# A change to a kernel

A Trainium2 kernel in raw Bass. Each change is traced through the code before it is run; then its result is given, and at the end why.

## The inputs

From the reference program:

~~~python
D_MODEL = 1024
BATCH = 1
SEQ = 1024
DEPTH = 1
N_META = 16
CHUNK = 128
HGRN_HEADS = 4
HGRN_HEAD_DIM = 128
HGRN_WIDTH = HGRN_HEADS * HGRN_HEAD_DIM
CONV_GROUPS = 4
CONV_WIDTH_CH = 512
CONV_K = 3
MIX_WIDTH = HGRN_WIDTH + CONV_WIDTH_CH
IN_PROJ_WIDTH = 4 * HGRN_WIDTH + 3 * CONV_WIDTH_CH
N_EXPERTS = 64
TOP_K = 8
EXPERT_FF = 256
SHARED_FF = 256
ROUTED_SCALE = 2.5
EXPERT_BLOCK = 128
EPS = 1e-6
kernel_name = 'hymba_hgrn2_shortconv_moe'
_drawn_inputs = setup_inputs
def setup_inputs(seed: int = 0) -> dict:
    key = jax.random.key(seed)
    ks = jax.random.split(key, 20)
    nrm = jax.random.normal
    return {
        'x': nrm(ks[0], (BATCH, SEQ, D_MODEL), jnp.float32),
        'meta_tokens': nrm(ks[1], (N_META, D_MODEL), jnp.float32),
        'norm_mix_g': 1.0 + 0.02 * nrm(ks[2], (DEPTH, D_MODEL), jnp.float32),
        'w_in': nrm(ks[3], (DEPTH, D_MODEL, IN_PROJ_WIDTH), jnp.float32) * D_MODEL ** -0.5,
        'lb_table': 0.5 * nrm(ks[4], (DEPTH + 1, HGRN_WIDTH), jnp.float32),
        'hgrn_norm_g': 1.0 + 0.02 * nrm(ks[5], (DEPTH, HGRN_WIDTH), jnp.float32),
        'conv_w': nrm(ks[6], (DEPTH, CONV_K, CONV_WIDTH_CH), jnp.float32) * CONV_K ** -0.5,
        'conv_norm_g': 1.0 + 0.02 * nrm(ks[7], (DEPTH, CONV_WIDTH_CH), jnp.float32),
        'w_out': nrm(ks[8], (DEPTH, MIX_WIDTH, D_MODEL), jnp.float32) * MIX_WIDTH ** -0.5,
        'norm_ffn_g': 1.0 + 0.02 * nrm(ks[9], (DEPTH, D_MODEL), jnp.float32),
        'w_router': nrm(ks[10], (DEPTH, D_MODEL, N_EXPERTS), jnp.float32) * D_MODEL ** -0.5,
        'router_bias': 0.01 * nrm(ks[11], (DEPTH, N_EXPERTS), jnp.float32),
        'w_gate_e': nrm(ks[12], (DEPTH, N_EXPERTS, D_MODEL, EXPERT_FF), jnp.float32) * D_MODEL ** -0.5,
        'w_up_e': nrm(ks[13], (DEPTH, N_EXPERTS, D_MODEL, EXPERT_FF), jnp.float32) * D_MODEL ** -0.5,
        'w_down_e': nrm(ks[14], (DEPTH, N_EXPERTS, EXPERT_FF, D_MODEL), jnp.float32) * EXPERT_FF ** -0.5,
        'w_gate_s': nrm(ks[15], (DEPTH, D_MODEL, SHARED_FF), jnp.float32) * D_MODEL ** -0.5,
        'w_up_s': nrm(ks[16], (DEPTH, D_MODEL, SHARED_FF), jnp.float32) * D_MODEL ** -0.5,
        'w_down_s': nrm(ks[17], (DEPTH, SHARED_FF, D_MODEL), jnp.float32) * SHARED_FF ** -0.5,
        'norm_final_g': 1.0 + 0.02 * nrm(ks[18], (D_MODEL,), jnp.float32),
    }
def setup_inputs(seed=0):
    import zlib
    import numpy as np
    out = dict(_drawn_inputs(seed))
    spreads = {}
    factors = {}
    for name, (base, spread) in spreads.items():
        noise = np.random.default_rng([zlib.crc32(name.encode()), seed]).standard_normal(out[name].shape)
        drawn = base * np.exp(spread * noise) if base else spread * noise
        out[name] = __import__('jax').numpy.asarray(drawn.astype(out[name].dtype))
    for name, factor in factors.items():
        out[name] = (out[name] * factor).astype(out[name].dtype)
    return out
~~~

## The kernel

This version passes the check below. Parts that the changes do not touch are left out, as marked.

~~~python
import concourse.bass as bass
from concourse import mybir
from contextlib import ExitStack
F32 = mybir.dt.float32
F32R = mybir.dt.float32r
I32 = mybir.dt.int32
ALU = mybir.AluOpType
ACT = mybir.ActivationFunctionType
P = 128
D = 1024
KT = D // P
T = 1024
TT = T // P
META = 16
ALL = META + T
HEADS = 4
HW = HEADS * P
E_N = 64
# ... lines 19 to 22 left out
CAP = 160
CAP1 = CAP - P
QUARTERS = P // CAP1
DQ = D // QUARTERS
ITEMS = E_N + (T * TOPK) // CAP + 3
PAIRS = ITEMS // 2
MORE = -(-T // CAP) - 1
CHUNKS = MORE + 1
TABLE_ROWS = E_N * CHUNKS + 1
# ... lines 32 to 34 left out
class Chain:
    def __init__(self, engine, sem):
        self.engine, self.sem, self.base, self.k = engine, sem, 0, 0
    def __call__(self, ins):
        ins.then_inc(self.sem, 1)
# ... lines 40 to 43 left out
        self.steps, self.base, self.k = steps, i * steps + self.start, 0
    def leave(self, turns):
        assert self.k == self.steps, (self.k, self.steps)
        self.base, self.k = self.start + turns * self.steps, 0
def bcast(ap, n):
    return ap.rearrange("p (a o) -> p a o", o=1).to_broadcast([ap.shape[0], ap.shape[1], n])
def shared(nc, tensors):
    with ExitStack() as ctx:
        return [ctx.enter_context(nc.sbuf_tensor(name, shape, F32R)) for name, shape in tensors]
def setup(nc, ctx, ins, K):
    def sb(name, shape, dt=F32):
        return ctx.enter_context(nc.sbuf_tensor(name, shape, dt))
    K.ident = sb("ident", [P, P])
    K.ones = sb("ones", [P, P])
    K.tab = sb("tables", [P, 4 * ITEMS + PAIRS])
    K.idx = [K.tab[:, k * ITEMS:(k + 1) * ITEMS].bitcast(I32) for k in range(2)]
    K.gate = [K.tab[:, (2 + k) * ITEMS:(3 + k) * ITEMS] for k in range(2)]
    K.rest = K.tab[:, 4 * ITEMS:4 * ITEMS + PAIRS].bitcast(I32)
    K.expert = sb("expert", [1, ITEMS], I32)
    K.pairs = sb("pairs", [1, 1], I32)
    K.eps = sb("eps", [P, 1])
    (K.WF,) = shared(nc, (("wf_parts", [P, 4, D]),))
    K.wi = sb("wi", [P, KT, HW])
    slots = K.wi[:, :, :].rearrange("p t n -> p (t n)")
    K.slot = [slots[:, i * D:i * D + D] for i in range(4)]
    (K.WQ,) = shared(nc, (("wq_parts", [P, 6, D]),))
    K.place = sb("place", [P, 2 * 3 * KT * FF])
# ... lines 71 to 77 stand in the diff
        return ctx_out.enter_context(nc.sbuf_tensor(name, shape, dt))
    (WI0,) = shared(nc, (("wi_high", [P, KT, HW]),))
    K.G = keep("G", [P, HEADS, T])
    (WI1,) = shared(nc, (("wi_low", [P, KT, HW]),))
    K.QO = keep("QO", [P, HEADS, T])
    K.V = K.place[:, 0:HEADS * ALL].rearrange("p (c t) -> p c t", t=ALL)
    K.ng = keep("ng", [P, 2, HEADS])
    with ExitStack() as ctx:
        def sb(name, shape, dt=F32):
            return ctx.enter_context(nc.sbuf_tensor(name, shape, dt))
        def ps(name, shape):
            return ctx.enter_context(nc.psum_tensor(name, shape, F32))
        sem = lambda n: ctx.enter_context(nc.semaphore(n))
        VT = sb("VT", [P, TT, HW])
        VM = K.tab[0:META, 0:HW]
        FP = K.G[:, :, :].rearrange("p h t -> p (h t)").rearrange("p (c h t) -> p c h t", c=TT, h=HEADS)
        FM = sb("FM", [P, HEADS, META])
        xt = K.place[:, 0:(TT + 1) * D].rearrange("p (j n) -> p j n", n=D)
        junk = K.place[:, (TT + 1) * D:(TT + 2) * D]
        xs = [K.place[:, (TT + 2 + i) * D:(TT + 3 + i) * D] for i in range(2)]
        (XP,) = shared(nc, (("xn_parts", [P, 2, D]),))
        XN = sb("xn", [P, 2, D])
        xn = [XN[:, i, :].rearrange("p (t n) -> p t n", t=KT) for i in range(2)]
        XM = sb("xm_parts", [P, 2, KT, META], F32R)
# ... lines 102 to 120 left out
        B = K.place[:, (HEADS + 1) * ALL:(HEADS + 1) * ALL + T]
        names = ("Z", "EZ", "SG", "KK", "BB", "QS", "QE", "DK", "KE", "KTS", "VC", "ST", "SCT")
        used = (HEADS + 1) * ALL + T
# ... lines 124 to 134 left out
        LF = Z
        DD, WW = ([spare[:, 2 * D + HW * (2 * k + i):2 * D + HW * (2 * k + i + 1)].rearrange("p (h t) -> p h t", h=HEADS)
                   for i in range(2)] for k in range(2))
        blast = sb("blast", [P, HEADS])
        oml, lb = lbw[:, 3, :], lbw[:, 2, :]
        bank = [ps(f"bank{i}", [P, 512]) for i in range(2)]
        bankm = ps("bankm", [P, 512])
        sc = [ps(f"sc{i}", [P, HEADS * P]) for i in range(2)]
        kt_ps, o_ps, st_ps = ps("kt_ps", [P, HEADS, P]), ps("o_ps", [P, HEADS, P]), ps("st_ps", [P, HEADS, P])
        pt = [s[:, :].rearrange("p (a n) -> p a n", a=4) for s in sc] + [kt_ps, o_ps]
        s_x = [sem(f"x_in{j}") for j in range(4)]
        s_m, s_wi = sem("meta_and_gmix_in"), sem("wi_in")
        s_c0, s_c = sem("consts_cleared"), sem("consts_set")
        s_ss, s_rt, s_rs = sem("squares_summed"), sem("root"), sem("rstd_ready")
        s_xs, s_tr = sem("x_scaled"), sem("x_transposed")
        s_ev, s_hi, s_lo = sem("xT_stored"), sem("xT_high"), sem("xT_low")
        s_w = [sem(f"w_in{i}") for i in range(4)]
        s_mm, s_out = sem("projected"), sem("projection_stored")
        s_cst0, s_cst = sem("masks_cleared"), sem("masks_set")
        s_d, s_t = sem("dve_steps"), sem("turns")
        s_vec, s_conv = sem("vectors_in"), sem("conv_steps")
        s_lbx, s_lbe = sem("lb_shifted"), sem("lb_exp")
        s_wsh, s_wsl = sem("w_high"), sem("w_low")
        s_pw, s_ph, s_pl = [sem(f"late_w_in{i}") for i in range(2)], sem("late_w_high"), sem("late_w_low")
# ... lines 159 to 164 stand in the diff
        s_kq = sem("kq_ready")
        s_o, s_oev, s_st, s_stk = sem("o_ready"), sem("o_stored"), sem("state_term"), sem("state_kept")
        block = ctx.enter_context(nc.Block())
        order = [TT] + list(range(TT))
        L1, L2 = HEADS, TT
        V_GROUPS = TT + 1
        NI = KT // 2
        FQ = V_GROUPS + 5 * L1
        LATE = 4 * HEADS
        CONV = 22
        WI_AT = 2
        def rows_of(c):
            return META if order[c] == TT else P
        @block.sync
        def _(sp):
            def load_x(j):
                if j >= 4:
                    sp.wait_ge(s_x[j - 4], 16)
                sp.dma_start(xt[:, j, :], x[:, j, :]).then_inc(s_x[j % 4], 16)
            sp.dma_start(xt[0:META, TT, :], ins["meta_tokens"]).then_inc(s_m, 16)
            sp.dma_start(gmix[:, :], ins["norm_mix_g"].rearrange("l (p t) -> p (l t)", t=KT)).then_inc(s_m, 16)
            load_x(0)
            load_x(1)
            sp.dma_start(K.wi[:, :, :], w_in[:, :, COL_I:COL_I + HW]).then_inc(s_wi, 16)
            for j in range(2, TT):
                load_x(j)
            for s, col in ((0, COL_F), (1, COL_Q)):
                sp.dma_start(wbuf[s], w_in[:, :, col:col + P]).then_inc(s_w[s], 16)
            sp.dma_start(cw[:, :, :].rearrange("p k h -> p (k h)"), ins["conv_w"].rearrange("l k (h p) -> p (l k h)", p=P),
                         allow_slow_non_contiguous=True).then_inc(s_vec, 16)
            for k, name in enumerate(("hgrn_norm_g", "conv_norm_g")):
                sp.dma_start(K.ng[:, k, :], ins[name].rearrange("l (h p) -> p (l h)", p=P),
                             allow_slow_non_contiguous=True).then_inc(s_vec, 16)
            sp.wait_ge(s_tr, TT + 1)
            sp.dma_start(lbt[:, :, :], ins["lb_table"].rearrange("l (h p) -> p l h", p=P),
                         allow_slow_non_contiguous=True).then_inc(s_vec, 16)
            with sp.Fori(1, L1) as i:
                for s, col in ((0, COL_F), (1, COL_Q)):
# ... lines 203 to 208 stand in the diff
            pool.memset(K.ones[:, :], 1.0).then_inc(s_c, 1)
            pool.memset(K.eps[:, :], EPS).then_inc(s_c, 1)
            pool.wait_ge(s_c0, 1)
            pool.affine_select(out=K.ident[:, :], in_=K.ident[:, :], compare_op=ALU.not_equal, fill=1.0,
                               base=0, pattern=[[-1, P]], channel_multiplier=1).then_inc(s_c, 1)
            pool.memset(restart[:, :, :], 1.0).then_inc(s_cst0, 1)
            pool.memset(masks[:, :, :], 1).then_inc(s_cst0, 1)
            pool.wait_ge(s_cst0, 2)
            pool.memset(restart[:, :, 0:1], 0.0).then_inc(s_cst, 1)
            for l, half in enumerate(LEVELS):
                n = 64 // half
                m = masks[:, l, :].rearrange("p (h b r) -> p h b r", h=HEADS, r=half)
                pool.affine_select(out=m, in_=m, compare_op=ALU.is_ge, fill=0.0, base=0,
                                   pattern=[[0, HEADS], [-2 * half, n], [0, half]], channel_multiplier=1).then_inc(s_cst0, 1)
                pool.wait_ge(s_cst0, 3 + l)
                pool.affine_select(out=m, in_=m, compare_op=ALU.is_ge, fill=0.0, base=half - 1,
                                   pattern=[[0, HEADS], [2 * half, n], [0, half]], channel_multiplier=-1).then_inc(s_cst, 1)
            pool.wait_ge(s_tr, TT + 1)
            def load_late(h, k):
                col = (COL_CV, COL_CV + HW, COL_GB + HW, COL_GB)[k]
                pool.dma_start(raws[k % 2].rearrange("p (t n) -> p t n", t=KT), w_in[:, :, bass.ds(h * P + col, P)]).then_inc(s_pw[k % 2], 16)
            for k in range(2):
                load_late(0, k)
            def store_late(h, k):
                pool.wait_ge(s_pl, h * 4 + (k + 1))
# ... lines 234 to 239 stand in the diff
                    load_late(h + k // 2, (k + 2) % 4)
            def load_parts(h, k):
                pool.wait_ge(s_ps[k % 2], 16 * (2 * h + k // 2 + 1))
                pool.wait_ge(s_mm, FQ + 10 * h + (-2, 0, 3, 6)[k])
                to = (K.WF[:, 0:2, :], WLO[:, :, :])[k % 2]
                pool.dma_start(to, parts_d[:, h * 4 + k, :, :]).then_inc(s_w[2 + k % 2], 16)
            for k in range(4):
                store_late(HEADS - 1, k)
                if k < 2:
                    load_late(HEADS - 1, k + 2)
                else:
                    load_parts(0, k - 2)
            pool.sem_inc(s_conv, CONV)
            pool.wait_ge(s_vec, 64)
            step = Chain(pool, s_conv)
            step.base = CONV
            for h in range(HEADS):
                stored = FQ + 10 * h
                V = K.V[:, h, :]
                y = V[:, META:ALL]
                half = T // 2
                load_parts(h, 2)
                for k in range(2):
                    pool.wait_ge(s_out, stored + 5 + k)
# ... lines 264 to 284 left out
        def _(pe):
# ... lines 286 to 289 left out
            def turned(c):
# ... lines 291 to 294 left out
                rows = xs[c % 2][0:n, :].rearrange("p (k t) -> p t k", t=KT)
# ... lines 296 to 298 left out
            def values(j):
                pe.wait_ge(s_lo, TT + 1 if j == TT else j + 2)
# ... lines 301 to 322 left out
            pe.wait_ge(s_c, 3)
# ... lines 324 to 422 left out
        def _(act):
            def root(c):
# ... lines 425 to 431 left out
                act.activation(junk[0:n, :], xt[0:n, j, :], ACT.Square,
# ... lines 433 to 458 left out
            act.wait_ge(s_c, 3)
            root(0)
            for c in range(TT + 1):
# ... lines 462 to 467 left out
                act.activation(xs[c % 2][0:n, :], xt[0:n, j, :], ACT.Copy, scale=rstd[0:n, j:j + 1]).then_inc(s_xs, 1)
# ... lines 469 to 538 left out
            def turn(h, r, ahead):
# ... lines 540 to 565 left out
                store(base, at + 2, C[:, META + 512:ALL] if r == 0 else B[:, 512:T], bank[1][:, :])
# ... lines 567 to 579 left out
                else:
                    store(base, 4, K.G[:, bass.ds(h, 1), 512:T], bank[1][:, :])
# ... lines 582 to 594 left out
        def _(dve):
# ... lines 596 to 601 left out
            def low(c):
# ... lines 603 to 606 left out
                tt(out, xn[c % 2][:, :, 0:n], h.bitcast(F32), ALU.subtract).then_inc(s_lo, 1)
# ... lines 608 to 617 left out
            for c in range(TT + 1):
# ... lines 619 to 624 left out
                if c >= 2:
                    dve.wait_ge(s_lo, c - 1)
# ... lines 627 to 652 left out
            for k in range(2):
                late_low(L1 - 1, k)
            def clamp(n, src):
                step(ts(Z[:, :, 0:n], src, Z_LOW, None, ALU.max))
                dve.sem_inc(s_zz, 1)
            def sigmoid(heads, n, turn):
                dve.wait_ge(s_ez, turn * 2)
                dve.sem_inc(s_t, 1)
                step(nc.vector.reciprocal(SG[:, heads, 0:n], SG[:, heads, 0:n]))
            def gate(n):
                dve.sem_inc(s_fv, 1)
                step(tt(EZ[:, :, 0:n], EZ[:, :, 0:n], SG[:, :, 0:n], ALU.mult))
            def sums(n, turn):
                step(tt(KK[:, :, 0:n], EZ[:, :, 0:n], bcast(oml, n), ALU.mult))
                dve.wait_ge(s_lf, turn)
                for h in range(HEADS) if n < P else ():
                    last = nc.vector.tensor_tensor_scan(BB[:, h, 0:n], restart[:, h, 0:n], LF[:, h, 0:n], 0.0, ALU.mult, ALU.add)
                if n == P:
                    last = nc.vector.tensor_tensor_scan(BB[:, :, :].rearrange("p h t -> p (h t)"),
                                                        restart[:, :, :].rearrange("p h t -> p (h t)"),
                                                        LF[:, :, :].rearrange("p h t -> p (h t)"), 0.0, ALU.mult, ALU.add)
                step(last)
            def end_log(n):
                step(tt(DK[:, :, 0:n], BB[:, :, n - 1:n].to_broadcast([P, HEADS, n]), BB[:, :, 0:n], ALU.subtract))
                dve.sem_inc(s_de, 1)
            dve.wait_ge(s_out, FQ - 2)
            dve.wait_ge(s_cst, 1 + len(LEVELS))
            clamp(META, FM[:, :, :])
            sigmoid(slice(0, HEADS), META, 1)
            gate(META)
            sums(META, 1)
            end_log(META)
            dve.wait_ge(s_ee, 1)
            step(tt(KE[:, :, 0:META], KK[:, :, 0:META], DK[:, :, 0:META], ALU.mult))
            dve.sem_inc(s_ke, 1)
            clamp(P, FP[:, 0, :, :])
            sigmoid(slice(0, HEADS), P, 2)
            gate(P)
            for k in range(2, 4):
                late_low(L1 - 1, k)
            dve.wait_ge(s_st, 1)
            step(nc.vector.tensor_copy(ST[:, :, :], st_ps[:, :, :]))
            dve.sem_inc(s_stk, 1)
            dve.sem_inc(s_oev, 1)
            dve.sem_inc(s_p, 1)
            sums(P, 2)
            dve.sem_inc(s_kq, 1)
            def halves(x, half):
                v = x.rearrange("p h (b z r) -> p (h b) z r", z=2, r=half)
                return v[:, :, 0, :], v[:, :, 1, :]
            def turn(i, ahead):
                NL = len(LEVELS)
                def logs(l):
                    half = LEVELS[l]
# ... lines 707 to 770 left out
def phase_out_route(nc, ins, K, xn2_d, acc_d, tbl_d):
    w_out = ins["w_out"].rearrange("l (c p) n -> p (l c) n", p=P)
    x = ins["x"].rearrange("b (j p) n -> p (b j) n", p=P)
    G, YC = K.G, K.V[:, :, META:ALL]
    with ExitStack() as ctx:
        def sb(name, shape, dt=F32):
            return ctx.enter_context(nc.sbuf_tensor(name, shape, dt))
        def ps(name, shape):
            return ctx.enter_context(nc.psum_tensor(name, shape, F32))
        sem = lambda n: ctx.enter_context(nc.semaphore(n))
        wo = sb("wo", [P, KT, D])
        wds = K.SW[:, 4 * D:6 * D].rearrange("p (f n) -> p f n", f=2)
        gffn = K.SW[:, 6 * D:7 * D]
        H = [K.SW[:, 7 * D:8 * D], sb("H1", [P, D])[:, :]] + K.slot
        NH = len(H)
        wgs, wus = (K.SW[:, 2 * k * D:2 * (k + 1) * D].rearrange("p (t f) -> p t f", t=KT) for k in range(2))
        work = K.place[:, HEADS * ALL:2 * HEADS * ALL]
        R = [work[:, i * D:i * D + D].rearrange("p (h t) -> p h t", h=2 * HEADS) for i in range(2)]
        X2 = [work[:, (2 + i) * D:(3 + i) * D] for i in range(2)]
        sg = [K.place[:, 2 * HEADS * ALL + i * HW:2 * HEADS * ALL + i * HW + HW].rearrange("p (h t) -> p h t", h=HEADS)
              for i in range(2)]
        junk = K.place[:, 2 * HEADS * ALL + 2 * D:2 * HEADS * ALL + 3 * D]
        tail = K.place[:, 2 * HEADS * ALL + 3 * D:]
        wr = tail[:, 0:KT * E_N].rearrange("p (t n) -> p t n", t=KT)
        bias = tail[:, KT * E_N:(KT + 1) * E_N]
        sh = sb("sh", [P, 2 * TT])
        SC, BI, RE, MK, MS, GT, T1, SL, trash = (sb(n, [P, E_N]) for n in ("SC", "BI", "RE", "MK", "MS", "GT", "T1", "SL", "trash"))
        e0 = sb("e0", [P, E_N])
        m8, s8 = sb("m8", [P, TOPK]), sb("s8", [P, TOPK])
        gs = sb("gs", [P, 1])
# ... lines 801 to 807 stand in the diff
        quarter, side, lowi, rowc, pidx = (sb(n, [P, 1]) for n in ("quarter", "side", "lowi", "rowc", "pidx"))
        rowi = sb("rowi", [ITEMS, 1], I32)
        twos = tail[0:1, (KT + 1) * E_N:(KT + 1) * E_N + 32]
        late = wo[:, 0:2, :].rearrange("p c n -> p (c n)")
        tbl = late[0:ITEMS, 0:2 * CAP].rearrange("i (c w) -> i c w", w=2)
        tbx = late[0:ITEMS, 320:320 + 2 * P].rearrange("i (k a c) -> i k a c", k=2, c=CAP1)
        tbq = late[0:ITEMS, 640:640 + 4 * CAP1].rearrange("i (h q c) -> i h q c", h=2, q=2)
        cnt, ext, inc, le, zero = (late[:, 768 + k * E_N:768 + (k + 1) * E_N] for k in range(5))
        tex, base, rw, exf = (late[:, 1152 + 16 * k:1152 + 16 * k + 1] for k in range(4))
        pr, tj = late[0:1, 1216:1217], late[0:1, 1232:1264]
        ms = [ps(f"ms{i}", [P, HEADS, P]) for i in range(2)]
        op = [ps(f"op{k}", [P, 512]) for k in range(2)]
        td = [ps(f"td{i}", [P, 4, P]) for i in range(2)]
# ... lines 821 to 828 stand in the diff
        s_sq, s_ms, s_rt = sem("squares"), sem("mean_squares"), sem("roots")
        s_y, s_op, s_h2 = sem("mixed"), sem("out_projected"), sem("residual_added")
        s_s2, s_r2, s_x2 = sem("squares_summed2"), sem("root2"), sem("xn2_ready")
        s_t2, s_e2 = sem("xn2_turned"), sem("xn2_kept")
        s_xw = [sem(f"xn2_written{i}") for i in range(2)]
        s_lg, s_sc, s_mk, s_ga, s_rk, s_sl = (sem(n) for n in ("logits", "scores_r", "chosen", "gates_r", "ranks", "ranks_read"))
        s_pay, s_sca, s_ti = sem("payload"), sem("table_scattered"), sem("table_in")
        s_gu, s_sg, s_hs, s_yd, s_a, s_ao = (sem(n) for n in ("shared_gate_up", "sig_shared", "hidden_shared", "shared_out",
                                                             "acc_tile", "acc_written"))
        s_all, s_ct, s_row, s_er = sem("all_chosen"), sem("counted"), sem("item_rows"), sem("experts_row")
        s_tx, s_tp, s_pre = sem("rest_repeated"), sem("table_turned"), sem("first_weights_in")
        s_d = sem("dve_steps2")
        block = ctx.enter_context(nc.Block())
        xn2v = xn2_d[0:T, :].rearrange("(j p) n -> p j n", p=P)
        accv = acc_d[0:T, :].rearrange("(j p) n -> p j n", p=P)
        tbl_rows = tbl_d.rearrange("(i c) w -> i (c w)", c=CAP)
        N_SET = 6
        LAG = 3
        SLOT_TILES = (2, 3, 4)
        def gu_of(j):
            return ms[0] if j == TT - 2 else gub
        @block.sync
        def _(sp):
            for k in range(2):
                sp.dma_start(wo[:, :, 512 * k:512 * k + 512], w_out[:, :, 512 * k:512 * k + 512]).then_inc(s_wo[k], 16)
            sp.dma_start(H[0], x[:, 0, :]).then_inc(s_h[0], 16)
            sp.dma_start(gffn[:, :], ins["norm_ffn_g"].to_broadcast([P, D])).then_inc(s_c, 16)
            sp.dma_start(wr, ins["w_router"].rearrange("l (p t) n -> p (l t) n", t=KT)).then_inc(s_w, 16)
            sp.dma_start(bias, ins["router_bias"].to_broadcast([P, E_N])).then_inc(s_w, 16)
            for j in range(1, NH):
                sp.dma_start(H[j], x[:, j, :]).then_inc(s_h[j], 16)
# ... lines 860 to 874 stand in the diff
            for j in range(TT):
                if j >= 5:
                    write_acc(j - 5)
                    if j - 5 + NH < TT:
                        sp.wait_ge(s_ao, 16 * (j - 4))
                        sp.dma_start(H[j - 5], x[:, j - 5 + NH, :]).then_inc(s_h[j - 5], 16)
                sp.wait_ge(s_x2, j + 1)
                sp.dma_start(xn2v[:, j, :], X2[j % 2]).then_inc(s_xw[j % 2], 16)
            for k in range(2):
                sp.wait_ge(s_xw[k], 16 * (TT // 2))
            sp.wait_ge(s_t2, TT)
            for e in range(2):
                for k, src in enumerate(expert_weights(ins)[:3 - e]):
                    sp.dma_start(K.WR[e][k][:, :].rearrange("p (o t f) -> p o t f", o=1, t=src.shape[2]), src[:, e:e + 1, :, :]) \
                        .then_inc(s_pre, 16)
            for j in range(TT - 5, TT):
                write_acc(j)
            sp.wait_ge(s_ao, 16 * (TT - len(SLOT_TILES)))
# ... lines 893 to 901 stand in the diff
            pool.iota(rowc[:, :], [[0, 1]], base=0, channel_multiplier=CHUNKS, allow_small_or_imprecise_dtypes=True).then_inc(s_k0, 1)
            pool.iota(e0[:, :], [[CHUNKS * CAP, E_N]], base=1, channel_multiplier=0, allow_small_or_imprecise_dtypes=True).then_inc(s_k, 1)
            pool.iota(pidx[:, :], [[0, 1]], base=-E_N, channel_multiplier=1, allow_small_or_imprecise_dtypes=True).then_inc(s_k, 1)
            pool.iota(twos, [[2, 32]], base=1, channel_multiplier=0, allow_small_or_imprecise_dtypes=True).then_inc(s_k, 1)
            pool.iota(pay[:, :, :, 0], [[P, TT], [0, TOPK]], base=0, channel_multiplier=1,
                      allow_small_or_imprecise_dtypes=True).then_inc(s_k, 1)
            pool.wait_ge(s_k0, 4)
            pool.affine_select(out=before[:, :], in_=before[:, :], compare_op=ALU.is_gt, fill=0.0,
                               base=0, pattern=[[1, P]], channel_multiplier=-1).then_inc(s_k, 1)
            pool.affine_select(out=pairsel[:, :], in_=pairsel[:, :], compare_op=ALU.is_ge, fill=0.0,
                               base=0, pattern=[[-2, PAIRS]], channel_multiplier=1).then_inc(s_k0, 1)
# ... lines 913 to 919 stand in the diff
                    pool.indirect_dma_start(tbl_d, bass.IndirectOffsetOnAxis(ap=si[:, j * TOPK + k:j * TOPK + k + 1], axis=0),
                                            pay[:, j, k, :], None).then_inc(s_sca, 16)
            pool.wait_ge(s_row, 1)
            pool.wait_ge(s_sca, 16 * TT * TOPK)
            pool.indirect_dma_start(tbl.rearrange("i c w -> i (c w)"), None, tbl_rows,
                                    bass.IndirectOffsetOnAxis(ap=rowi[:, :], axis=0)).then_inc(s_ti, 16)
            pool.wait_ge(s_ag, 16 * len(SLOT_TILES))
            pool.wait_ge(s_ix, 1)
            pool.indirect_dma_start(K.slot[0], None, xn2_d, bass.IndirectOffsetOnAxis(ap=K.idx[0][:, 0:1], axis=0)) \
                .then_inc(K.s_g[0], 16)
            pool.indirect_dma_start(K.slot[2][:, 0:D // 2], None, xn2_d.rearrange("r (h n) -> (r h) n", h=2), bass.IndirectOffsetOnAxis(ap=K.rest[:, 0:1], axis=0)) \
                .then_inc(K.s_gr, 16)
            pool.indirect_dma_start(K.slot[1], None, xn2_d, bass.IndirectOffsetOnAxis(ap=K.idx[0][:, 1:2], axis=0)) \
                .then_inc(K.s_g[1], 16)
            pool.wait_ge(s_ti, 16)
        @block.tensor
        def _(pe):
            done = {"turn": 0, "down": 0}
            def means(j):
                pe.wait_ge(s_sq, j + 1)
                if j:
                    pe.wait_ge(s_rt, j)
                for k in range(2):
                    last = pe.matmul(ms[k][:, :, :].rearrange("p h t -> p (h t)"), K.ones[:, :],
                                     R[j % 2][:, HEADS * k:HEADS * k + HEADS, :].rearrange("p h t -> p (h t)"), start=True, stop=True)
                last.then_inc(s_ms, 1)
            def project(j, half, part):
                pe.wait_ge(s_y, 2 * j + part + 1)
                if part == 0:
                    if j:
                        pe.wait_ge(s_h2, 2 * (j - 1) + half + 1)
                    else:
                        pe.wait_ge(s_wo[half], 16)
# ... lines 953 to 984 left out
                if j:
                    last = pe.matmul(sm[:, E_N:2 * E_N], K.ones[:, :], MS[:, :], start=False, stop=True)
                last.then_inc(s_rk, 1)
            def hidden(j):
                if j == 0:
                    pe.wait_ge(s_ws, 48)
                else:
                    pe.wait_ge(s_hs, j if gu_of(j) is gub and gu_of(j - 1) is gub else j - 1)
                out = gu_of(j)
                for k, w in enumerate((wgs, wus)):
                    for f in range(2):
                        for t in range(KT):
                            last = pe.matmul(out[:, 2 * k + f, :], w[:, t, f * P:f * P + P], K.xT[:, t, j * P:j * P + P],
                                             start=(t == 0), stop=(t == KT - 1))
                last.then_inc(s_gu, 1)
            def down(j):
                pe.wait_ge(s_hs, j + 1)
                pe.wait_ge(s_e2, done["turn"])
                if j:
                    pe.wait_ge(s_a, j)
                for half in range(2):
                    out = td[half][:, :, :].rearrange("p a n -> p (a n)")
                    for f in range(2):
                        last = pe.matmul(out, hs[:, f, :], wds[:, f, 512 * half:512 * half + 512], start=(f == 0), stop=(f == 1))
# ... lines 1009 to 1018 stand in the diff
                    means(j + 2)
                if j >= 1:
                    turn(j - 1)
                    project(j, 1, 0)
                project(j, 1, 1)
                if j >= 1:
                    logits(j - 1)
                if j >= LAG:
                    hidden(j - LAG)
                if j == TT - 1:
                    turn(j)
                if j >= 1:
                    ranks(j - 1)
                if j >= LAG + 1:
                    down(j - LAG - 1)
            logits(TT - 1)
            hidden(TT - 3)
            ranks(TT - 1)
            down(TT - 4)
            pe.wait_ge(s_all, 1)
            pe.matmul(sm[:, 2 * E_N:3 * E_N], K.ones[:, :], MS[:, :], start=True, stop=True).then_inc(s_ct, 1)
            hidden(TT - 2)
            down(TT - 3)
# ... lines 1042 to 1049 left out
                pe.transpose(op[1][:, 2 * P + k * ITEMS:2 * P + (k + 1) * ITEMS], tbx[:, k, :, :].rearrange("i a c -> i (a c)"),
                             K.ident[0:ITEMS, 0:ITEMS])
            pe.matmul(ms[1][:, 0, 0:PAIRS], tbq[:, :, :, :].rearrange("i h q c -> i (h q c)"), pairsel[:, :],
                      start=True, stop=True).then_inc(s_tp, 1)
            down(TT - 2)
            down(TT - 1)
        @block.scalar
        def _(act):
            def squares(j):
                if j >= 2:
                    act.wait_ge(s_y, 2 * j - 2)
                act.activation(R[j % 2][:, 0:HEADS, :], K.QO[:, :, j * P:j * P + P], ACT.Square)
                act.activation(R[j % 2][:, HEADS:2 * HEADS, :], YC[:, :, j * P:j * P + P], ACT.Square).then_inc(s_sq, 1)
            def roots(j):
                act.wait_ge(s_ms, j + 1)
                for k in range(2):
                    last = act.activation(R[j % 2][:, HEADS * k:HEADS * k + HEADS, :], ms[k][:, :, :], ACT.Sqrt,
                                          bias=K.eps[:, 0:1], scale=1.0 / P)
                last.then_inc(s_rt, 1)
            def keep(j):
                act.wait_ge(s_t2, j + 1)
                for k in range(2):
                    last = act.copy(K.xT[:, 4 * k:4 * k + 4, j * P:j * P + P], td[k][:, :, :])
                last.then_inc(s_e2, 1)
# ... lines 1074 to 1081 stand in the diff
                act.activation(sh[:, TT + j:TT + j + 1], sh[:, j:j + 1], ACT.Sqrt, bias=K.eps[:, 0:1], scale=1.0 / D).then_inc(s_r2, 1)
            def score(j):
                act.wait_ge(s_lg, j + 1)
                if j:
                    act.wait_ge(s_ga, j)
                act.activation(SC[:, :], sm[:, 0:E_N], ACT.Sigmoid).then_inc(s_sc, 1)
            def shared_sigmoid(j):
                act.wait_ge(s_gu, j + 1)
                if j:
                    act.wait_ge(s_hs, j)
                act.activation(sgs[:, :, :], gu_of(j)[:, 0:2, :], ACT.Sigmoid).then_inc(s_sg, 1)
            def gate_sigmoid(j):
                if j >= 2:
                    act.wait_ge(s_y, 2 * j - 2)
                act.activation(sg[j % 2], G[:, :, j * P:j * P + P], ACT.Sigmoid).then_inc(s_sig, 1)
            squares(0)
            roots(0)
            gate_sigmoid(0)
            gate_sigmoid(1)
            squares(1)
            roots(1)
            for j in range(TT):
                if j + 2 < TT:
                    squares(j + 2)
# ... lines 1106 to 1120 left out
        def _(dve):
            step = Chain(dve, s_d)
            tt, ts, stt = nc.vector.tensor_tensor, nc.vector.tensor_scalar, nc.vector.scalar_tensor_tensor
            def mix(j):
# ... lines 1125 to 1144 left out
            def normed(j):
                if j == 0:
                    dve.wait_ge(s_c, 16)
# ... lines 1148 to 1201 left out
            mix(0)
# ... lines 1203 to 1206 left out
            for j in range(TT):
                if j + 1 < TT:
                    mix(j + 1)
# ... lines 1210 to 1225 left out
            step(ts(ext, cnt, float(CAP), None, ALU.is_gt))
            for m in range(2, MORE + 1):
                step(stt(ext, cnt, float(m * CAP), ext, ALU.is_gt, ALU.add))
# ... lines 1229 to 1235 left out
            step(ts(rowi[:, :], rw[0:ITEMS, :], float(TABLE_ROWS - 1), None, ALU.min))
# ... lines 1237 to 1251 left out
            for k in range(2):
                nc.vector.tensor_copy(tbx[:, k, :, :], tbl[:, P:CAP, k].rearrange("i (o c) -> i o c", o=1)
                                      .to_broadcast([ITEMS, QUARTERS, CAP1])).then_inc(s_tx, 1)
            for q in range(2):
                ts(tbq[:, :, q, :], tbl[:, P:CAP, 0].rearrange("i (o c) -> i o c", o=1).to_broadcast([ITEMS, 2, CAP1]),
# ... lines 1257 to 1267 left out
def expert_weights(ins):
    return (ins["w_gate_e"].rearrange("l e (p t) f -> p (l e) t f", t=KT),
            ins["w_up_e"].rearrange("l e (p t) f -> p (l e) t f", t=KT),
            ins["w_down_e"].rearrange("l e (f p) n -> p (l e) f n", p=P))
def phase_experts(nc, ins, K, xn2_d, acc_d, out):
    weights = expert_weights(ins)
    WR = K.WR
    with ExitStack() as ctx:
        def sb(name, shape, dt=F32):
            return ctx.enter_context(nc.sbuf_tensor(name, shape, dt))
        def ps(name, shape):
            return ctx.enter_context(nc.psum_tensor(name, shape, F32))
        sem = lambda n: ctx.enter_context(nc.semaphore(n))
# ... lines 1281 to 1284 left out
        XS = sb("XS", [P, 2, KT, CAP])
        SS = sb("SS", [P, 2, CAP])
        HF = [sb(f"HF{i}", [P, 2, CAP]) for i in two]
# ... lines 1288 to 1295 left out
        halves_d = xn2_d.rearrange("r (h n) -> (r h) n", h=2)
        acc_q = acc_d.rearrange("r (j n) -> (r j) n", j=QUARTERS)
        gu = [ps(f"gu{f}", [P, 2, CAP]) for f in two]
# ... lines 1299 to 1312 left out
        junk = [sb(f"junkf{i}", [P, D]) for i in two]
# ... lines 1314 to 1317 left out
        accv = acc_d[0:T, :].rearrange("(j p) n -> p j n", p=P)
        outv = out.rearrange("b (j p) n -> p (b j) n", p=P)
        turn = {e: sem(f"turn_{e}") for e in ("sp", "pool")}
# ... lines 1321 to 1325 left out
        def _(sp):
# ... lines 1327 to 1332 left out
                        sp.sem_inc(turn["sp"], 1)
                        sp.wait_ge(s_yr, n - 1)
                        sp.sem_inc(turn["sp"], 1)
                    elif k == 0:
                        sp.wait_ge(s_gu, n * 2 - 2)
                        sp.sem_inc(turn["sp"], 1)
# ... lines 1339 to 1346 left out
            sp.dma_start(gf[:, :], ins["norm_final_g"].rearrange("(o n) -> o n", o=1).to_broadcast([P, D])).then_inc(s_gf, 16)
# ... lines 1348 to 1354 left out
            sp.sem_inc(turn["sp"], 1)
# ... lines 1356 to 1364 left out
        def _(pool):
            def gather(q, n):
# ... lines 1367 to 1369 left out
                pool.indirect_dma_start(XG[q][:, :], None, xn2_d, bass.IndirectOffsetOnAxis(ap=gi[q][:, :], axis=0)) \
# ... lines 1371 to 1381 left out
            def add_rows(n, q):
# ... lines 1383 to 1395 left out
                pool.indirect_dma_start(acc_d, bass.IndirectOffsetOnAxis(ap=si[q][0][:, :], axis=0), YE[q][:, :], None,
# ... lines 1397 to 1442 left out
        def _(pe):
# ... lines 1444 to 1464 left out
            def down_rest(q, n):
# ... lines 1466 to 1469 left out
                for f in two:
                    for j in range(QUARTERS):
                        last = pe.matmul(yr[j * CAP1:(j + 1) * CAP1, :], HF[q][:, f, P:CAP], raw[:, f, j * DQ:(j + 1) * DQ],
# ... lines 1473 to 1520 left out
        def _(act):
# ... lines 1522 to 1530 left out
            def keep_rest(h, m):
                act.wait_ge(s_tr, m + 1)
                act.copy(XS[:, :, 4 * h:4 * h + 4, P:CAP],
# ... lines 1534 to 1577 left out
            for j in range(TT):
# ... lines 1579 to 1581 left out
                act.activation(junk[j % 2][:, :], A[j][:, :], ACT.Square, accum_out=ss[:, j:j + 1]).then_inc(s_s, 1)
# ... lines 1583 to 1614 left out
                    turn_(i, q, 2)
            step.leave(last)
            turn_(last, 0, 2)
            turn_(last, 1, 1)
            turn_(last + 1, 0, 0)
            dve.wait_ge(s_gf, 16)
            for j in range(TT):
                dve.wait_ge(s_r, j + 2)
                nc.vector.reciprocal(rt[:, j:j + 1], rt[:, j:j + 1]).then_inc(s_rc, 1)
                dve.wait_ge(s_rc, j + 1)
                nc.vector.scalar_tensor_tensor(A[j][:, :], A[j][:, :], rt[:, j:j + 1], gf[:, :], ALU.mult, ALU.mult).then_inc(s_o, 1)
def build(nc, ins, out):
    xn2_d = nc.dram_tensor("xn2_rows", (T + CAP, D), F32, kind="Internal").ap()
    acc_d = nc.dram_tensor("acc_rows", (T + CAP, D), F32, kind="Internal").ap()
    tbl_d = nc.dram_tensor("slot_table", (TABLE_ROWS * CAP, 2), F32, kind="Internal").ap()
    parts_d = nc.dram_tensor("late_parts", (P, 4 * HEADS, 2, D), F32R, kind="Internal").ap()
    class Kept:
        pass
    K = Kept()
    with ExitStack() as ctx:
        setup(nc, ctx, ins, K)
        with ExitStack() as wide:
            (K.XH,) = shared(nc, (("xT_high", [P, KT, T]),))
            K.xT = wide.enter_context(nc.sbuf_tensor("xT", [P, KT, T], F32))
# ... lines 1639 to 1645 stand in the diff
        "w_router", "router_bias", "w_gate_e", "w_up_e", "w_down_e", "w_gate_s", "w_up_s", "w_down_s", "norm_final_g"]
def kernel(**inputs):
    import numpy as np
    import concourse.bacc as bacc
    from concourse.bass_utils import run_bass_kernel_spmd
    nc = bacc.Bacc("TRN2", target_bir_lowering=False, num_devices=1)
    arrays, ins = {}, {}
    for name in _INS:
        a = np.ascontiguousarray(inputs[name])
        arrays[f"in_{name}"] = a
        ins[name] = nc.dram_tensor(f"in_{name}", a.shape, mybir.dt.from_np(a.dtype), kind="ExternalInput").ap()
    out = nc.dram_tensor("out_0", (1, T, D), F32, kind="ExternalOutput").ap()
    build(nc, ins, out)
    r = run_bass_kernel_spmd(nc, [arrays], core_ids=[0])
    return r.results[0]["out_0"]
~~~

## The check

Each version is built for the chip and then run in the instruction-level simulator with its race detector on. The run must end, and the outputs must be finite and agree with the reference within bounds. A version can fail by a data race, a semaphore race, a deadlock, NaN or inf, wrong values, a read of memory that it has not written, or a refusal by the build. The simulator fills memory that was never written with NaN and refuses most reads of bytes that still belong to an earlier tile.

## Change 1, to the kernel above

~~~diff
--- before.py
+++ after.py
@@ -71,7 +71,7 @@
     K.s_g = [ctx.enter_context(nc.semaphore(f"gathered{i}")) for i in range(2)]
     K.s_gr = ctx.enter_context(nc.semaphore("rest_gathered"))
     K.WR = [[K.place[:, (3 * i + k) * KT * FF:(3 * i + k + 1) * KT * FF] for k in range(3)] for i in range(2)]
-def phase_front(nc, ctx_out, ins, K, parts_d):
+def phase_front(nc, ctx_out, ins, K, parts_d, xn2_d, acc_d, tbl_d):
     w_in = ins["w_in"].rearrange("l (p t) n -> p (l t) n", t=KT)
     x = ins["x"].rearrange("b (j p) n -> p (b j) n", p=P)
     def keep(name, shape, dt=F32):
@@ -159,6 +159,9 @@
         s_ps = [sem(f"late_w_stored{i}") for i in range(2)]
         s_ez, s_zz, s_fv, s_lf = sem("exp_z"), sem("z_held"), sem("f_ready"), sem("log_f")
         s_cp = sem("chunk_copied")
+        s_blank, s_blanks = sem("blank_rows"), sem("blank_rows_written")
+        blank, fill = XN[:, 0, :], XN[:, 1, 0:2 * CAP].rearrange("p (c w) -> p c w", w=2)
+        tbl_rows = tbl_d.rearrange("(i c) w -> i (c w)", c=CAP)
         s_dd, s_ww0, s_ww, s_s, s_p = sem("decay_logs"), sem("decays"), sem("factors"), sem("scores"), sem("scores_kept")
         s_de, s_ee = sem("end_logs"), sem("end_decays")
         s_ke, s_kt, s_kts = sem("k_end"), sem("k_end_turned"), sem("k_end_stored")
@@ -203,6 +206,18 @@
                     sp.wait_ge(s_wsl, i * 2 + (NI + s - 1))
                     sp.sem_inc(s_t, 1)
                     sp.dma_start(wbuf[s], w_in[:, :, bass.ds(i * P + col, P)]).then_inc(s_w[s], 16)
+            sp.wait_ge(s_blank, 3)
+            writes = 0
+            for a in range(0, TABLE_ROWS, P):
+                n = min(P, TABLE_ROWS - a)
+                sp.dma_start(tbl_rows[a:a + n, :], fill[0:n, :, :].rearrange("i c w -> i (c w)")).then_inc(s_blanks, 16)
+                writes += 1
+            for a in range(T, T + CAP, P):
+                n = min(P, T + CAP - a)
+                sp.dma_start(xn2_d[a:a + n, :], blank[0:n, :]).then_inc(s_blanks, 16)
+                sp.dma_start(acc_d[a:a + n, :], blank[0:n, :]).then_inc(s_blanks, 16)
+                writes += 2
+            sp.wait_ge(s_blanks, 16 * writes)
         @block.gpsimd
         def _(pool):
             pool.memset(K.ident[:, :], 0.0).then_inc(s_c0, 1)
@@ -234,6 +249,10 @@
                 pool.sem_inc(s_t, 1)
                 pool.dma_start(parts_d[:, bass.ds(h * 4 + k, 1), :, :], duo[k % 2].rearrange("p (o k) n -> p o k n", o=1)) \
                     .then_inc(s_ps[k % 2], 16)
+            pool.wait_ge(s_lo, TT + 1)
+            pool.memset(blank, 0.0).then_inc(s_blank, 1)
+            pool.iota(fill[:, :, 0], [[1, CAP]], base=T, channel_multiplier=0, allow_small_or_imprecise_dtypes=True).then_inc(s_blank, 1)
+            pool.memset(fill[:, :, 1:2], 0.0).then_inc(s_blank, 1)
             with pool.Fori(0, HEADS - 1) as h:
                 for k in range(4):
                     store_late(h, k)
@@ -801,7 +820,6 @@
         si = sb("si", [P, TT * TOPK], I32)
         pay = sb("pay", [P, TT, TOPK, 2])
         before = sb("before", [P, P])
-        fill = sb("fill", [P, CAP, 2])
         sgs, hs = sb("sgs", [P, 2, P]), sb("hs", [P, 2, P])
         pairsel = sb("pairsel", [ITEMS, PAIRS])
         par = sb("par", [ITEMS, 2])
@@ -821,8 +839,7 @@
         gub = ps("gub", [P, 4, P])
         sm = ps("sm", [P, 4 * E_N])
         s_w, s_ws = sem("router_in"), sem("shared_in")
-        s_wo, s_c, s_z = [sem(f"wo_in{i}") for i in range(2)], sem("gffn_in"), sem("zero_row")
-        s_zo, s_fi, s_fo = sem("zero_rows_written"), sem("table_blank"), sem("table_blank_written")
+        s_wo, s_c = [sem(f"wo_in{i}") for i in range(2)], sem("gffn_in")
         s_h = [sem(f"h_in{i}") for i in range(NH)]
         s_k0, s_k = sem("patterns_cleared"), sem("patterns_set")
         s_sig, s_ag, s_ix = sem("sigmoids"), sem("slots_written"), sem("indices_ready")
@@ -860,15 +877,6 @@
             sp.dma_start(wgs, ins["w_gate_s"].rearrange("l (p t) n -> p (l t) n", t=KT)).then_inc(s_ws, 16)
             sp.dma_start(wus, ins["w_up_s"].rearrange("l (p t) n -> p (l t) n", t=KT)).then_inc(s_ws, 16)
             sp.dma_start(wds[:, :, :], ins["w_down_s"].rearrange("l (f p) n -> p (l f) n", p=P)).then_inc(s_ws, 16)
-            sp.wait_ge(s_fi, 2)
-            for a in range(0, TABLE_ROWS, P):
-                n = min(P, TABLE_ROWS - a)
-                sp.dma_start(tbl_rows[a:a + n, :], fill[0:n, :, :].rearrange("i c w -> i (c w)")).then_inc(s_fo, 16)
-            sp.wait_ge(s_z, 1)
-            for a in range(T, T + CAP, P):
-                n = min(P, T + CAP - a)
-                sp.dma_start(xn2_d[a:a + n, :], junk[0:n, :]).then_inc(s_zo, 16)
-                sp.dma_start(acc_d[a:a + n, :], junk[0:n, :]).then_inc(s_zo, 16)
             def write_acc(j):
                 sp.wait_ge(s_a, j + 1)
                 sp.dma_start(accv[:, j, :], H[j % NH]).then_inc(s_ag if j in SLOT_TILES else s_ao, 16)
@@ -893,9 +901,6 @@
             sp.wait_ge(s_pre, 16 * 5)
         @block.gpsimd
         def _(pool):
-            pool.memset(junk, 0.0).then_inc(s_z, 1)
-            pool.iota(fill[:, :, 0], [[1, CAP]], base=T, channel_multiplier=0, allow_small_or_imprecise_dtypes=True).then_inc(s_fi, 1)
-            pool.memset(fill[:, :, 1:2], 0.0).then_inc(s_fi, 1)
             pool.memset(before[:, :], 1.0).then_inc(s_k0, 1)
             pool.memset(pairsel[:, :], 1.0).then_inc(s_k0, 1)
             pool.iota(lowi[:, :], [[0, 1]], base=0, channel_multiplier=1, allow_small_or_imprecise_dtypes=True).then_inc(s_k0, 1)
@@ -913,7 +918,6 @@
             pool.wait_ge(s_k0, 5)
             pool.affine_select(out=pairsel[:, :], in_=pairsel[:, :], compare_op=ALU.is_ge, fill=0.0,
                                base=1, pattern=[[2, PAIRS]], channel_multiplier=-1).then_inc(s_k, 1)
-            pool.wait_ge(s_fo, 16 * -(-TABLE_ROWS // P))
             for j in range(TT):
                 pool.wait_ge(s_pay, j + 1)
                 for k in range(TOPK):
@@ -1009,10 +1013,10 @@
                 last.then_inc(s_yd, 1)
                 done["down"] += 1
             means(0)
-            means(1)
             for j in range(TT):
                 project(j, 0, 0)
                 if j == 0:
+                    means(1)
                     project(j, 1, 0)
                 project(j, 0, 1)
                 if j + 2 < TT:
@@ -1074,8 +1078,6 @@
             def row_squares(j):
                 if j:
                     act.wait_ge(s_s2, j)
-                else:
-                    act.wait_ge(s_zo, 64)
                 act.wait_ge(s_h2, 2 * j + 2)
                 act.activation(junk, H[j % NH], ACT.Square, accum_out=sh[:, j:j + 1]).then_inc(s_s2, 1)
                 act.wait_ge(s_s2, j + 1)
@@ -1639,7 +1641,7 @@
             with ExitStack() as mix:
                 (K.XL,) = shared(nc, (("xT_low", [P, KT, T]),))
                 K.SW = mix.enter_context(nc.sbuf_tensor("SW", [P, KT * T], F32))
-                phase_front(nc, mix, ins, K, parts_d)
+                phase_front(nc, mix, ins, K, parts_d, xn2_d, acc_d, tbl_d)
                 phase_out_route(nc, ins, K, xn2_d, acc_d, tbl_d)
         phase_experts(nc, ins, K, xn2_d, acc_d, out)
 _INS = ["x", "meta_tokens", "norm_mix_g", "w_in", "lb_table", "hgrn_norm_g", "conv_w", "conv_norm_g", "w_out", "norm_ffn_g",
~~~

### Trace

1. Hunks in order.
- Signature: `phase_front` gains `xn2_d, acc_d, tbl_d`.
- New semaphores `s_blank`, `s_blanks`; views `blank = XN[:, 0, :]`, `fill = XN[:, 1, 0:2*CAP]`, `tbl_rows`.
- Front SP: waits `s_blank` 3, writes the blank table and pad rows, waits `s_blanks`.
- Front Pool: `wait_ge(s_lo, TT + 1)`, memset, iota, memset into `XN`, one `s_blank` increment each.
- Route: tensor `fill` and semaphores `s_z, s_zo, s_fi, s_fo` removed.
- Route SP: blank writes removed with the waits on `s_fi` and `s_z`.
- Route Pool: `memset(junk)`, the fill setup and the wait on `s_fo` removed.
- Route PE: `means(1)` moves behind `project(0, 0, 0)`; touches `ms[0..1]`, `op[0]`, `s_sq`, `s_rt`, `s_y`.
- Route ACT: the wait on `s_zo` 64 removed.
- Call site updated.

2. Shapes and counts. TOPK is defined in omitted lines; the reference gives 8. MORE = ceil(1024/160) − 1 = 6, CHUNKS = 7, TABLE_ROWS = 64·7 + 1 = 449. The table loop runs a = 0, 128, 256, 384 with n = 128, 128, 128, 65, which is 4 writes. The pad loop runs a = 1024, 1152 with n = 128, 32, also 4 writes, agreeing with the old `s_zo, 64`. The last wait is 16·8 = 128, the full sum of all DMAs on `s_blanks`, so no subset of completions meets it. `fill` spans 320 of 1024 columns in `XN[:, 1, :]`, matching a table row of CAP·2 = 320 values. Row 1152 + 32 = 1184 = T + CAP stays inside `xn2_d` and `acc_d`.

3. Operands. `XN` is F32 SBUF, so Pool may write it, and the SP DMAs are F32 to F32 with no cast. All bytes read are written first: `memset(blank)` covers all 1024 columns, the iota covers element 0 of each pair, the memset covers element 1. The three writes are disjoint element sets and none reads another's output, so Pool core ordering does not enter. `sp.wait_ge(s_blank, 3)` needs all three increments, each attached to its instruction.

4. Does Pool overwrite `XN` while the x phase still reads it? `xn[i]` alias both halves. The printed reader is `tt(out, xn[c % 2][:, :, 0:n], h.bitcast(F32), ALU.subtract).then_inc(s_lo, 1)`. With c = 0..8 there are nine such increments, so `s_lo` ≥ 9 means `low(8)` completed. c = 8 uses `xn[0]` and c = 7 uses `xn[1]`, and both lie inside that count. The rewrite of `xn` in the loop is guarded by `dve.wait_ge(s_lo, c - 1)` for c ≥ 2: at c = 2 it waits for `low(0)`, at c = 8 for `low(6)`. So `s_lo` is already the release signal for that buffer. `low` also reads `h`, the high part, so whoever forms `h` from `xn` finished before it. The new wait takes the last value of that same release count.

5. Is `XN` used again later in the front phase? The line `(XP,) = shared(nc, (("xn_parts", [P, 2, D]),))` frees its tensor on return, and `XN` has the same shape, so the two plausibly share bytes. The definitions of `raws`, `duo`, `wbuf`, `WLO` and `spare` are left out, as are the uses of `XP`. This matters because `load_late(0, 0)` and `load_late(0, 1)` are issued into `raws` after `s_tr` ≥ 9 and before the new memsets. If `raws` lay in `XN`, that earlier load would land on `xn` guarded only by `s_tr`, while the evacuation of the last transpose and `low(8)` come after `s_tr` = 9. That argues against `raws` being in `XN`. No printed line places a later access there.

6. Lifetime of the DMA reads. SP reads `XN` only after its `Fori(1, L1)` loop, whose last trip i = 3 waits `s_wsl` ≥ 6 + 4 + 1 − 1 = 10. So `blank` and `fill` must stay intact until well into the projection stage, which holds under step 5. `sp.wait_ge(s_blanks, 128)` then keeps SP in the block until the reads have landed, before `XN` is released.

7. Can the new waits close a cycle? Pool now waits `s_lo` ≥ 9 ahead of its `Fori`. `low` belongs to the x loop, and Pool has by then set the constants and issued both `load_late` DMAs. Everything Pool does afterwards starts with `store_late`, waiting on `s_pl`, which belongs to late-weight work; the printed `late_low` calls follow the x loop on DVE. SP waits `s_blank` after its last weight load, and Pool's three increments depend on nothing SP issues after its x loads. Before the block's end nothing waits on SP after that point. Both waits can be met.

8. Removed waits. `s_fo` ordered the table blank before the scatter into `tbl_d`; `s_zo` ordered pad rows before later gathers. The writes now complete inside the front block through the `s_blanks` wait. The route block opens with unguarded accesses to front data: `squares(0)` reads `K.QO` and `YC` with no wait. That correctness rests on the block boundary separating all engines, and the scatter sits behind the same boundary. In addition SP issues the `H[0]` load after its `s_blanks` wait, and `s_pay` descends from it through `s_h2`, the logits and the gates, so the scatter is ordered by semaphores too. For route `junk`, the printed access is `act.activation(junk, H[j % NH], ACT.Square, accum_out=...)`, a write only, so the removed memset leaves no unwritten read. The `s_k0` counts 4 and 5 never included the removed instructions.

9. Moved `means(1)`: deadlock? New PE order is `means(0)`, `project(0,0,0)`, `means(1)`, `project(0,1,0)`, `project(0,0,1)`. `project(0,0,0)` waits `s_y` ≥ 1 and `s_wo[0]`. `s_y` = 1 comes from `mix(0)`, which needs `roots(0)` and `gate_sigmoid(0)`, and ACT issues both before anything of tile 1. `means(1)` waits `s_sq` ≥ 2 and `s_rt` ≥ 1, given by `squares(1)` and `roots(0)`, neither of which waits on a projection. ACT's `roots(1)` waits `s_ms` ≥ 2, now slightly later. Lines 1203 to 1206, between `mix(0)` and the DVE loop, are left out; the printed order has `mix(0)` first, so `s_y` ≥ 1 does not depend on `s_ms` = 2.

10. Moved `means(1)`: hazards? It overwrites `ms[k]` after `s_rt` ≥ 1, when `roots(0)` has finished reading those banks. It reads `R[1]` after `s_sq` ≥ 2. `project(0,0,0)` opens a group in `op[0]`, continued by part 1. `ms[k]` is [128, 4, 128] F32, 2048 bytes, and `op[k]` is 512 F32, a full bank each. The Trainium skill, PSUM — Partial Sum Buffer, states that a first matmul clears the written bits only in the bank holding its output, so `start=True` into `ms` leaves the `op[0]` partial sum accumulating. `s_ms` still counts 1, 2, 3 in tile order, since `means(2)` follows in the same trip.

11. Weighing. Counts, shapes, moved writes and the PE reordering all close on printed lines. The riskiest new access is Pool's write into `XN`, closed by `pool.wait_ge(s_lo, TT + 1)`; the later DMA reads are closed by the `s_blank` and `s_blanks` waits. The remaining doubt is an omitted alias of `XN` through `XP`, which would show as a data race. The forecast is a pass.

Verdict before the run: it passes the check (chance of passing: 71 in 100).

### Result

The version failed with a data race.

~~~text
RaceCondition: Single-core race (core 0)
WRITE(xn_parts) without proper synchronization with prior op WRITE(xn) which is Pool instruction #29, but this WRITE is only synchronized with Pool instructions through #25.
Prior Instruction I-149 :  PL Memset wait:S[xT_low]>=9 out=[dt.float32@xn_set:[[2048, 128], [1, 1024]]] mode=Const constant=0  update:S[blank_rows]++1
Current Instruction I-1613 : ACT Activation out=[dt.float32r@xn_parts_set:[[2048, 128], [1, 1024]]] in=[dt.float32@place_set+3072:[[12288, 128], [1, 1024]], 0, 1, 0] func=ActivationFunctionType.Copy  update:S[late_w_high]++1
~~~

## Trying a fix

The current instruction is ACT's I-1613, a Copy writing 1024 columns of xn_parts and counting late_w_high (`s_ph`). The prior one is Pool's I-149, `pool.memset(blank, 0.0)` into xn. `shared` frees `XP` before `XN` is allocated, so both names hold the same bytes, which ACT reuses for late weights. `load_late(0, k)` precedes the memset, so its `s_pw` releases ACT without ordering Pool's fill; ACT is ordered only through Pool #25, while the memset is #29. SP's blank writes, behind its `Fori`, also read bytes the late weights may have replaced. The change's Pool block set this off. A repair can finish fill and reads before the first late weight. Pool can enforce this with `s_blanks` before `load_late(0, 0)`; ACT likely waits `s_pw` there. If there are any, waiting for the last late store would leave later hidden users unordered.

~~~diff
--- before.py
+++ after.py
@@ -202,9 +202,4 @@
             sp.dma_start(lbt[:, :, :], ins["lb_table"].rearrange("l (h p) -> p l h", p=P),
                          allow_slow_non_contiguous=True).then_inc(s_vec, 16)
-            with sp.Fori(1, L1) as i:
-                for s, col in ((0, COL_F), (1, COL_Q)):
-                    sp.wait_ge(s_wsl, i * 2 + (NI + s - 1))
-                    sp.sem_inc(s_t, 1)
-                    sp.dma_start(wbuf[s], w_in[:, :, bass.ds(i * P + col, P)]).then_inc(s_w[s], 16)
             sp.wait_ge(s_blank, 3)
             writes = 0
@@ -218,4 +213,9 @@
                 sp.dma_start(acc_d[a:a + n, :], blank[0:n, :]).then_inc(s_blanks, 16)
                 writes += 2
+            with sp.Fori(1, L1) as i:
+                for s, col in ((0, COL_F), (1, COL_Q)):
+                    sp.wait_ge(s_wsl, i * 2 + (NI + s - 1))
+                    sp.sem_inc(s_t, 1)
+                    sp.dma_start(wbuf[s], w_in[:, :, bass.ds(i * P + col, P)]).then_inc(s_w[s], 16)
             sp.wait_ge(s_blanks, 16 * writes)
         @block.gpsimd
@@ -243,4 +243,9 @@
                 col = (COL_CV, COL_CV + HW, COL_GB + HW, COL_GB)[k]
                 pool.dma_start(raws[k % 2].rearrange("p (t n) -> p t n", t=KT), w_in[:, :, bass.ds(h * P + col, P)]).then_inc(s_pw[k % 2], 16)
+            pool.wait_ge(s_lo, TT + 1)
+            pool.memset(blank, 0.0).then_inc(s_blank, 1)
+            pool.iota(fill[:, :, 0], [[1, CAP]], base=T, channel_multiplier=0, allow_small_or_imprecise_dtypes=True).then_inc(s_blank, 1)
+            pool.memset(fill[:, :, 1:2], 0.0).then_inc(s_blank, 1)
+            pool.wait_ge(s_blanks, 16 * (-(-TABLE_ROWS // P) + 2 * -(-CAP // P)))
             for k in range(2):
                 load_late(0, k)
@@ -250,8 +255,4 @@
                 pool.dma_start(parts_d[:, bass.ds(h * 4 + k, 1), :, :], duo[k % 2].rearrange("p (o k) n -> p o k n", o=1)) \
                     .then_inc(s_ps[k % 2], 16)
-            pool.wait_ge(s_lo, TT + 1)
-            pool.memset(blank, 0.0).then_inc(s_blank, 1)
-            pool.iota(fill[:, :, 0], [[1, CAP]], base=T, channel_multiplier=0, allow_small_or_imprecise_dtypes=True).then_inc(s_blank, 1)
-            pool.memset(fill[:, :, 1:2], 0.0).then_inc(s_blank, 1)
             with pool.Fori(0, HEADS - 1) as h:
                 for k in range(4):
~~~

The chain is Pool's fill, `s_blank`, SP's writes, `s_blanks` at 16 * (4 + 4) = 128, `load_late`, `s_pw`, then likely ACT. It orders both fill and reads before late weights reuse the bytes, with no added space. A deadlock would follow if the work behind `s_lo` 9 waited for a late load, which the printed order argues against. The main risk is a left-out `XP` user not ordered by `s_pw`; the report names only late weights, so a pass is likelier. Chance of passing: 83 in 100.

The patched version passed the check.

The run confirms the pair is ordered and that no deadlock follows; it was not run on a chip. The patch cures the fault. It rests on a left-out wait of ACT that follows from a late load, likely on `s_pw`; the pass bears out the order, but not which semaphore carries it. "Would leave later hidden users unordered" is untested: no run tried that placement. Given up: the first two late loads no longer start at `s_tr` = 9, but wait for `s_lo` = 9 and eight blank writes. SP's weight loads in its `Fori` now also wait for `s_blank` 3 and are issued behind the blank writes.

## Why change 1 failed

The rule comes from the code: a tensor from `shared` gives its bytes to the next one allocated, so a borrower of `XN` has to be done before the next writer under the name `XP`. Before the change no printed line had Pool write there; the route phase used its own `fill` and `junk`.

A chip would likely be harmed (not run). The Trainium skill, Trainium Architecture — The Big Picture, calls unsynchronised access to the same memory a real hazard. Either zeros replace weight parts, or weight parts reach the pad rows.

The trace in hindsight. Step 5 found the alias, "the two plausibly share bytes", then tested only `raws` and closed on absence: "No printed line places a later access there." It took `XP` to be dead after the x loop without checking. Clearing `raws` was likely right, since I-1613 reads `place_set+3072`, but `duo` was listed and never tested.

The ACT write is left out, yet the printed code made it likely. `parts_d` is `(P, 4 * HEADS, 2, D)` F32R, `XP` is `[P, 2, D]` F32R, and `store_late` sends `duo[k % 2]` to `parts_d` in the loop right after the new memsets.

Step 6, "which holds under step 5", falls with it: SP read `blank` only after `s_wsl` ≥ 10, with nothing keeping the ACT write off it. Step 11 is false in calling the Pool write "closed by `pool.wait_ge(s_lo, TT + 1)`"; that wait orders earlier readers, not later writers. It is also false in calling the DMA reads "closed by the `s_blank` and `s_blanks` waits": in the failing version only SP waits on those two. For the same reason "moved writes" do not "close on printed lines". The patched version adds the missing order through Pool's wait on `s_blanks`. The counts in steps 2, 4 and 6 are correct.

To carry over. When a change borrows a buffer as scratch and that buffer is allocated right after a `shared(...)` tensor, so that their bytes may overlap, look for later accesses under the other name. A wait on the old readers orders only the start of the borrowing; later writers have to be ordered after the new writes and after the DMAs that read them, for example by a wait of their own or through a step that they already wait for.
